# A change to a kernel

A Trainium2 kernel in Tile for eight cores. Each change is traced through the code before it is run; then its result is given, and at the end why.

## The inputs

From the reference program:

~~~python
D_MODEL = 1024
BATCH = 1
SEQ = 512
DEPTH = 1
NORM_EPS = 1e-6
D_FF = 2816
ATTN_HEAD_DIM = 64
ATTN_HEADS_PER_GROUP = 4
ATTN_GROUPS = ((128, 1), (512, 4), (2048, 16))
N_ATTN_GROUPS = 3
ATTN_WIDTH = N_ATTN_GROUPS * ATTN_HEADS_PER_GROUP * ATTN_HEAD_DIM
ATTN_OUT_WIDTH = ATTN_HEADS_PER_GROUP * ATTN_HEAD_DIM
ROPE_THETA = 500000.0
ROPE_DIM = ATTN_HEAD_DIM // 4
RWKV_HEAD_DIM = 64
RWKV_WIDTH = D_MODEL
RWKV_HEADS = RWKV_WIDTH // RWKV_HEAD_DIM
DECAY_LORA = 64
ICLR_LORA = 64
GATE_LORA = 160
RWKV_GN_EPS = 64e-5
RWKV_STREAM = 3 * RWKV_WIDTH + DECAY_LORA + ICLR_LORA + GATE_LORA
IN_COLS = 3 * ATTN_WIDTH + RWKV_STREAM + 2 * D_MODEL
kernel_name = 'hybrid_dilated_attn_rwkv7_macaron'
_drawn_inputs = setup_float32
def setup_float32(seed: int = 0) -> dict:
    key = jax.random.key(0)
    ks = iter(jax.random.split(key, 40))
    f32 = jnp.float32
    def nrm(shape, scale):
        return jax.random.normal(next(ks), shape, f32) * scale
    def gain(shape):
        return 1.0 + 0.05 * jax.random.normal(next(ks), shape, f32)
    L, D, F = DEPTH, D_MODEL, D_FF
    RW, H, N = RWKV_WIDTH, RWKV_HEADS, RWKV_HEAD_DIM
    return {
        'x': nrm((BATCH, SEQ, D), 1.0),
        'ffn1_norm': gain((L, D)),
        'ffn1_w_gate': nrm((L, D, F), D ** -0.5),
        'ffn1_w_up': nrm((L, D, F), D ** -0.5),
        'ffn1_w_down': nrm((L, F, D), F ** -0.5),
        'mix_norm': gain((L, D)),
        'w_in': nrm((L, D, IN_COLS), D ** -0.5),
        'gate_bias': nrm((L, 2 * D), 0.1),
        'attn_w_up': nrm((L, ATTN_OUT_WIDTH, D), ATTN_OUT_WIDTH ** -0.5),
        'rwkv_mu': jax.random.uniform(next(ks), (L, RWKV_STREAM), f32),
        'rwkv_w0': jax.random.uniform(next(ks), (L, RW), f32, -6.0, -1.0),
        'rwkv_w2': nrm((L, DECAY_LORA, RW), 0.1 * DECAY_LORA ** -0.5),
        'rwkv_a0': nrm((L, RW), 0.1),
        'rwkv_a2': nrm((L, ICLR_LORA, RW), 0.1 * ICLR_LORA ** -0.5),
        'rwkv_g2': nrm((L, GATE_LORA, RW), GATE_LORA ** -0.5),
        'rwkv_k_k': 0.85 + 0.05 * jax.random.normal(next(ks), (L, RW), f32),
        'rwkv_k_a': gain((L, RW)),
        'rwkv_r_k': nrm((L, H, N), 0.1),
        'rwkv_ln_w': gain((L, RW)),
        'rwkv_ln_b': nrm((L, RW), 0.02),
        'rwkv_w_out': nrm((L, RW, D), RW ** -0.5),
        'w_o': nrm((L, D, D), D ** -0.5),
        'ffn2_norm': gain((L, D)),
        'ffn2_w_gate': nrm((L, D, F), D ** -0.5),
        'ffn2_w_up': nrm((L, D, F), D ** -0.5),
        'ffn2_w_down': nrm((L, F, D), F ** -0.5),
        'final_norm': gain((D,)),
    }
def setup_float32(seed=0):
    import zlib
    import numpy as np
    out = dict(_drawn_inputs(seed))
    spreads = {}
    factors = {'gate_bias': 4.987,
     'rwkv_w2': 8.0,
     'rwkv_a0': 4.375,
     'rwkv_a2': 4.751,
     'rwkv_k_k': 4.424,
     'rwkv_k_a': 3.643,
     'rwkv_ln_w': 4.351,
     'rwkv_ln_b': 8.0,
     'ffn2_norm': 2.961}
    for name, (base, spread) in spreads.items():
        noise = np.random.default_rng([zlib.crc32(name.encode()), seed]).standard_normal(out[name].shape)
        drawn = base * np.exp(spread * noise) if base else spread * noise
        out[name] = jnp.asarray(drawn.astype(out[name].dtype))
    for name, factor in factors.items():
        out[name] = (out[name] * factor).astype(out[name].dtype)
    return out
def setup_inputs():
    return {k: jnp.asarray(v).astype(jnp.bfloat16) for k, v in setup_float32(0).items()}
~~~

## The kernel

This version passes the check below. Parts that the changes do not touch are left out, as marked.

~~~python
import numpy as np
import concourse.bass as bass
from concourse import mybir
FP = mybir.dt.float32
BF = mybir.dt.bfloat16
AF = mybir.ActivationFunctionType
OP = mybir.AluOpType
ALL = ("core_a", "core_b", "hbm")
GROUPS = [list(range(8))]
DBG_NAMES = []
DBG = False
S, D, F = 512, 1024, 2816
FC = F // 8
EPS = 1e-6
GN_EPS = 64e-5
EXPM05 = float(np.exp(-0.5))
PIECES = ((0, 128), (128, 128), (256, 96))
C_R, C_K, C_V, C_L, C_G = 2304, 3328, 4352, 5376, 5664
def input_shard_spec():
    col3 = (None, None, ALL)
    row2 = (None, ALL)
    return {
        "ffn1_w_gate": col3, "ffn1_w_up": col3, "ffn1_w_down": col3,
        "ffn2_w_gate": col3, "ffn2_w_up": col3, "ffn2_w_down": col3,
        "attn_w_up": col3, "rwkv_w2": col3, "rwkv_a2": col3, "rwkv_g2": col3,
        "rwkv_w_out": col3, "w_o": col3,
        "rwkv_w0": row2, "rwkv_a0": row2, "rwkv_k_k": row2, "rwkv_k_a": row2,
        "rwkv_ln_w": row2, "rwkv_ln_b": row2, "mix_norm": row2, "ffn2_norm": row2,
        "rwkv_r_k": (None, ALL, None), "final_norm": (ALL,),
    }
def _bf16(a):
    import ml_dtypes
    return np.ascontiguousarray(a).astype(ml_dtypes.bfloat16)
def _constants():
# ... lines 35 to 51 left out
    P, J = pl[:, None], i64[None, :]
# ... lines 53 to 68 left out
    def rope(pos):
        ang = pos[None, :].astype(np.float64) * inv[:, None]
        c = np.ones((64, len(pos)))
        s = np.zeros((64, len(pos)))
        c[0:8] = c[8:16] = np.cos(ang)
        s[0:8] = s[8:16] = np.sin(ang)
        return np.concatenate([c, c], 0), np.concatenate([s, s], 0)
# ... lines 76 to 94 left out
def kernel(tc, ins, outs):
    nc = tc.nc
    V, A, T, G, SP = nc.vector, nc.scalar, nc.tensor, nc.gpsimd, nc.sync
# ... lines 98 to 101 left out
    HS = (slice(0, 64), slice(64, 128))
    PAT = "R p f -> S p R f"
    LNEXP = "natural_log_exp_and_others"
    def dbg(name, ap):
        if DBG:
            t = nc.dram_tensor("dbg_" + name, list(ap.shape), ap.dtype)
            DBG_NAMES.append("dbg_" + name)
            SP.dma_start(out=t[tuple(slice(None) for _ in ap.shape)], in_=ap)
    ET = mybir.EngineType
    def after(inst, *others, sync=False):
        cls = mybir.DependencyClass.Sync if sync else mybir.DependencyClass.NoSync
        for o in others:
            tc.add_manual_dep(inst.ins, o.ins.name, mybir.DependencyInfo(cls, mybir.DependencyReason.SCHED_ONLY), reason="order")
        return inst
    from contextlib import ExitStack
    with ExitStack() as es:
        sb = es.enter_context(tc.sbuf_pool(name="sb", bufs=1))
        wk = es.enter_context(tc.sbuf_pool(name="wk", bufs=2))
        ps = es.enter_context(tc.psum_pool(name="ps", bufs=1))
        pcur = [sb]
        def st(shape, dt, name, tag=None, pool=None):
            return (pool or pcur[0]).tile(shape, dt, name=name, tag=tag or name)
        def scope(name):
            return tc.sbuf_pool(name=name, bufs=1, reuse_waits="tile")
        def pj(shape=(128, 512), dt=FP):
            return ps.tile(list(shape), dt, name="pj", tag="pj", bufs=3)
        def pkk(shape=(128, 512), dt=FP):
            return ps.tile(list(shape), dt, name="pkk", tag="pkk", bufs=1)
        def ph(H, shape=(128, 512), dt=FP):
            return ps.tile(list(shape), dt, name=f"ph{H}", tag=f"ph{H}", bufs=2)
# ... lines 132 to 136 left out
        half_g = G.snap(pidg % 2)
# ... lines 138 to 157 left out
        def vload(names, ap, n=128):
            i = len(vidx)
            for q, nm in enumerate(names):
                vidx[nm] = i + q
            G.dma_start(out=vrow[i:i + len(names), 0:n], in_=ap)
# ... lines 163 to 170 left out
        def load_down(name, src, pool, deps=None):
            w = st([128, 3, 8, 128], BF, name, pool=pool)
            v = src.rearrange("(r f) d -> f r d", r=8)
            for i, (o, n) in enumerate(PIECES):
                d = SP.dma_start(out=w[0:n, i, :, :], in_=v[o:o + n, :, :])
                if deps:
                    after(d, *deps, sync=True)
            return w
        wd1 = load_down("wd1", ins["ffn1_w_down"][0], p1p)
        cm = st([128, main_np.shape[1]], BF, "cm")
        def K(name):
            o, n = offs[name]
            return cm[:, o:o + n]
        win = ins["w_in"][0].rearrange("(k p) c -> p k c", p=128)
        w_lora = st([128, 8, 288], BF, "w_lora")
# ... lines 186 to 188 left out
        def mm(out, lhsT, rhs, start=True, stop=True):
            return T.matmul(out, lhsT=lhsT, rhs=rhs, start=start, stop=stop)
# ... lines 191 to 193 left out
        def rsqrt(out, in_, ei, scale=1.0):
            a = A.activation(out, in_, AF.Ln, scale=scale, bias=eps[0:in_.shape[0], ei:ei + 1])
            b = A.activation(out, out, AF.Exp, scale=-0.5)
            return a, b
        def coll(bufs, sems):
            return tc.collective(replica_groups=GROUPS, shared_outs=bufs, sems=sems)
        def send(cc, sem, out, in_, pat=PAT):
            inc = cc.remote_dma_broadcast_einops(out, in_, remote_sem=sem, repeat=pat)
            cc.wait_inc(sem, inc, acquire=[out])
# ... lines 203 to 214 left out
        for t in range(4):
            junk = wk.tile([128, 1024], BF, name="junk", tag="b2k", bufs=2)
# ... lines 217 to 229 left out
        def token_scales():
            for q in range(2):
                mm(pr1[:], onesf[:], dg[:, q].rearrange("p a b -> p (a b)"), q == 0, q == 1)
            V.tensor_copy(rsb1[:], pr1[:])
        def ffn_hidden(cc, sems, halls, h, wgu, rsb, tag, first, mid=None):
            sit = iter(sems)
            for i, (o, n) in enumerate(PIECES):
                pg, pu = pj(), pj()
                PH = ((pg, o), (pu, FC + o))
# ... lines 239 to 250 left out
                sg = wk.tile([128, 512], BF, name="sg", tag="sg")
                hid = wk.tile([128, 512], BF, name="hid" + tag, tag=f"hid{i}", bufs=1)
                gs = wk.tile([128, 512], FP, name="gs", tag="f32", bufs=2)
# ... lines 254 to 266 left out
        def send_ss(cc, sem, x, ssall, n=512):
            sq = wk.tile([128, 512], BF, name="sq", tag="sq")
            pq = ph(1, [1, 512])
            sso = wk.tile([1, 512], BF, name="sso", tag="sso", bufs=1)
            hv = [slice(c0, c0 + 256) for c0 in range(0, n, 256)]
            for c in hv:
                A.activation(sq[:, c], x[:, c], AF.Square)
                mm(pq[0:1, c], ones_c[:], sq[:, c])
            for c in hv:
                last = V.tensor_copy(sso[:, c], pq[0:1, c])
            send(cc, sem, ssall, sso[:, 0:n], "R p f -> S (R p) f")
            return last
        def token_rs(ssall, out, n=512):
            pb = ph(0)
            mm(pb[:, 0:n], ones16[:], ssall[:, 0:n])
            t = wk.tile([128, 512], FP, name="lnrs", tag="f32", bufs=2)
            a = A.activation(t[:, 0:n], pb[:, 0:n], AF.Ln, bias=eps[:, 0:1])
            return pb, (a, A.activation(out, t[:, 0:n], AF.Exp, scale=-0.5))
        xall = st([128, 8, 512], BF, "xall")
# ... lines 286 to 290 left out
        vd = st([128, 8], FP, "vd")
        def vc(name, n=128):
            i = vidx[name]
            return vec[0:n, i:i + 1]
        with coll([h[:] for h in halls] + [xall[:], ssall[:]], 7) as cc:
# ... lines 296 to 306 left out
            for i, nm in enumerate(("rwkv_w0", "rwkv_a0", "rwkv_k_a")):
                V.tensor_scalar(vd[:, i:i + 1], vc(nm), 0.5, None, OP.mult)
            V.tensor_scalar(vd[:, 3:4], vc("rwkv_k_a"), -0.5, 1.0, OP.mult, OP.add)
            V.tensor_scalar(vd[:, 4:5], vc("gbA"), 0.5, None, OP.mult)
            V.tensor_scalar(vd[:, 5:6], vc("gbR"), 0.5, None, OP.mult)
            V.tensor_scalar(vd[:, 6:7], vc("mix_norm"), 0.5, None, OP.mult)
            V.tensor_scalar(vd[:, 7:8], vc("ffn2_norm"), 0.5, None, OP.mult)
            xog = st([128, 512], FP, "xog", pool=p1p)
            V.tensor_scalar(xog[:], xoT[:], vc("mix_norm"), None, OP.mult)
            om = st([128, 8], FP, "om", pool=sb)
            for i, nm in enumerate(("mu_r", "mu_v", "mu_l1", "mu_l2", "mu_l0", "mu_k")):
                V.tensor_scalar(om[:, i:i + 1], vc(nm), -1.0, 1.0, OP.mult, OP.add)
            pds = [ph(0, [128, 256]) for _ in range(2)]
            for grp in ((0, 1), (2,)):
                for H in range(2):
# ... lines 322 to 326 left out
            for H in range(2):
                hs = slice(H * 256, (H + 1) * 256)
                f = [lambda: V.scalar_tensor_tensor(xg[:, hs], pds[H][:], vd[:, 6:7], xog[:, hs], OP.mult, OP.add),
                     lambda: V.scalar_tensor_tensor(x1[:, hs], pds[H][:], 0.5, xoT[:, hs], OP.mult, OP.add)]
                for g_ in f if H == 0 else f[::-1]:
                    g_()
                send(cc, cc.sems[4 + H], xall[:, :, hs], xg[:, hs])
            dbg("x1", x1[:])
            ssi = send_ss(cc, cc.sems[6], x1, ssall[:])
        def late(out, in_):
            after(SP.dma_start(out=out, in_=in_), ssi, sync=True)
# ... lines 338 to 341 left out
        def load_at(sls):
            for sl, (part, g) in sls:
                late(w_at[:, :, sl, :], win[:, :, bass.ds(j_sp * 64 + part * 768 + g * 256, 64)])
        slots = list(enumerate(((1, 0), (2, 0), (0, 1), (0, 2), (1, 1), (1, 2), (2, 1), (2, 2), (0, 0))))
        late(cm[:], cmain_d[:, :])
        cpc = st([128, pc_np.shape[2]], BF, "cpc")
        late(cpc[:, 0:512], cpc_d[bass.ds(half_sp, 1), :, 0:512].rearrange("a p f -> (a p) f"))
        load_at(slots[:2])
        g2 = st([128, 2, 128], BF, "g2")
        late(g2[:, 0, :], ins["rwkv_g2"][0][0:128, :])
        late(g2[0:32, 1, :], ins["rwkv_g2"][0][128:160, :])
        load_at(slots[2:])
        late(cpc[:, 512:], cpc_d[bass.ds(half_sp, 1), :, 512:].rearrange("a p f -> (a p) f"))
        w_g = st([128, 2, 8, 128], BF, "w_g")
        for i in range(2):
            late(w_g[:, i], win[:, :, bass.ds(pid * 128 + C_G + i * 1024, 128)])
        w_up = st([64, 4, 128], BF, "w_up")
        late(w_up[:], ins["attn_w_up"][0].rearrange("(j p) c -> p j c", p=64))
# ... lines 360 to 371 left out
        x2g = st([128, 512], BF, "x2g")
        x2all = xall
        mall = st([128, 8, 512], BF, "mall")
        ss2all = [st([8, 256], BF, f"ss2all{q}") for q in range(2)]
# ... lines 376 to 379 left out
        atall = st([64, 8, 256], BF, "atall")
        oall = st([128, 8, 512], BF, "oall")
        rsbh = st([128, 512], BF, "rsbh")
        def proj(wfn, n=128, rhs=None, out=None, src=None):
            p = pj() if out is None else out
            for k in range(8):
                mm(p[0:n, :] if out is None else p, wfn(k), src[:, k, :] if rhs is None else rhs(k), k == 0, k == 7)
            return p
        c3 = lambda ap: ap.rearrange("p (m i) -> p m i", i=64)
        rmask = st([128, 8, 64], BF, "rmask")
        G.memset(rmask[:], 1.0)
# ... lines 391 to 395 left out
        blkr = st([128, 128], BF, "blkr")
        G.tensor_scalar(blkr[:], blk, vc("r_k"), None, OP.mult)
        tha = st([128, 512], BF, "tha")
        cs = st([128, 512], FP, "cs")
# ... lines 400 to 407 left out
        def raw(p, wfn, H):
            for k in range(8):
                r = mm(p[:, H * 256:(H + 1) * 256], wfn(k), xall[:, k, H * 256:(H + 1) * 256], k == 0, k == 7)
            return r
        WL, WK, WR, WV = (lambda k: w_lora[:, k, 0:128]), (lambda k: w_rkv[:, 0, k, :]), (lambda k: w_rkv[:, 1, k, :]), (lambda k: w_rkv[:, 2, k, :])
        ml, mk_, mr, mv = vc("mu_l0"), vc("mu_k"), vc("mu_r"), vc("mu_v")
        ol, ok_, or_, ov = om[:, 4:5], om[:, 5:6], om[:, 0:1], om[:, 1:2]
        mae = tc.manual_schedule(engines={ET.Activation, ET.DVE, ET.Pool})
        mae.__enter__()
        HB = (slice(0, 256), slice(256, 512))
        rz = st([128, 512], BF, "rz")
        vz = st([128, 512], BF, "vz")
        cosp, sinp = cpc[:, 0:256], cpc[:, 256:512]
        rsq = st([128, 256], BF, "rsq")
        cosr = st([128, 256], BF, "cosr")
        sinr = st([128, 256], BF, "sinr")
        def zs(p, z, cut=False):
            for c in (HB if cut else (slice(0, 512),)):
                V.tensor_tensor(z[:, c], p[:, c], rsbh[:, c], OP.mult)
        def mix_a(q, z, omc, mu, n=128):
            V.tensor_scalar(oall[0:n, q, :], z[0:n, :], omc, None, OP.mult)
            V.tensor_scalar(oall[0:n, q + 1, :], z[0:n, :], mu, None, OP.mult)
        def mix_b(e, q, o, n=128):
            e.tensor_copy(o[0:n, 0:1], oall[0:n, q, 0:1])
            e.tensor_tensor(o[0:n, 1:512], oall[0:n, q, 1:512], oall[0:n, q + 1, 0:511], OP.add)
        def mix(q, z, o, omc, mu):
            mix_a(q, z, omc, mu)
            mix_b(V, q, o)
        zl0 = st([128, 512], BF, "zl0")
        kz = st([128, 512], BF, "kz")
        zr = [wk.tile([128, 512], BF, name="zr", tag="zr", bufs=3) for _ in range(3)]
        p_l, p_k, p_r = pj(), pj(), pj()
        raw(p_l, WL, 0)
        raw(p_k, WK, 0)
        token_rs(ssall, rsbh[:])
        A.preload_act_table_set("exp_and_others")
        raw(p_l, WL, 1)
        zs(p_l, zr[0], True)
        mix(0, zr[0], zl0, ol, ml)
        raw(p_k, WK, 1)
        A.activation(zl0[0:64, :], zl0[0:64, :], AF.Tanh)
        raw(p_r, WR, 0)
        pu_ = ph(0)
        mm(pu_[:], w2[0:64, :], zl0[0:64, :])
        pa_ = ph(1)
        mm(pa_[:], w2[64:128, :], zl0[64:128, :])
        thw = wk.tile([128, 512], FP, name="thw", tag="f32", bufs=2)
        A.activation(thw[:], pu_[:], AF.Tanh, scale=0.5, bias=vd[:, 0:1])
        A.activation(tha[:], pa_[:], AF.Tanh, scale=0.5, bias=vd[:, 1:2])
        A.preload_act_table_set(LNEXP)
        zs(p_k, zr[1])
        mix(2, zr[1], kz, ok_, mk_)
        raw(p_r, WR, 1)
        kk = wk.tile([128, 512], BF, name="kk", tag="kk", bufs=1)
        ksq = wk.tile([128, 512], BF, name="ksq", tag="sq")
        V.tensor_scalar(kk[:], kz[:], vc("rwkv_k_k"), None, OP.mult)
        V.tensor_tensor(ksq[:], kk[:], kk[:], OP.mult)
        lw = wk.tile([128, 512], FP, name="lw", tag="f32", bufs=2)
        V.tensor_scalar(lw[:], thw[:], 1.0, -0.5 * EXPM05, OP.add, OP.mult)
        rm = rmask[:].rearrange("p a b -> p (a b)")
        def scan(H):
            V.tensor_tensor_scan(cs[:, HB[H]], rm[:, HB[H]], lw[:, HB[H]], 0.0, OP.mult, OP.add)
        p_v = pj()
        raw(p_v, WV, 0)
        pk = ph(0)
        mm(pk[:], blk, ksq[:])
        raw(p_v, WV, 1)
        inv = wk.tile([128, 512], FP, name="inv", tag="inv", bufs=1)
        invh = wk.tile([128, 512], BF, name="invh", tag="d", bufs=2)
        nak = wk.tile([128, 512], BF, name="nak", tag="d", bufs=2)
        scan(0)
        V.tensor_scalar(inv[:, HB[0]], pk[:, HB[0]], 1e-24, None, OP.max)
        G.tensor_scalar(nak[:], tha[:], -0.5, -0.5, OP.mult, OP.add)
        G.tensor_scalar(kf[:], tha[:], vd[:, 2:3], vd[:, 3:4], OP.mult, OP.add)
        G.tensor_tensor(kf[:], kf[:], kz[:], OP.mult)
        for H in range(2):
# ... lines 484 to 487 left out
            if H == 0:
                V.tensor_scalar(inv[:, HB[1]], pk[:, HB[1]], 1e-24, None, OP.max)
                scan(1)
                zs(p_r, zr[2])
                mix_a(4, zr[2], or_, mr)
                mix_b(G, 4, rz)
        A.activation(pc[:], c3(cs[:])[:, :, 63], AF.Exp)
        for H in range(2):
# ... lines 496 to 500 left out
        def b4(name, n=4, w=64):
            return K(name).unsqueeze(1).broadcast_to([128, n, w])
        def f4(ap):
            return ap.rearrange("p n h i -> p (n h) i")
        big, bigK, nat, ATs, cur, aoff, az, Wt = [{} for _ in range(8)]
        def tk(H, n, c):
            o = H * 256 + n * 128 + c * 64
            return slice(o, o + 64)
        def b4c(name, o, w, n=2):
            return K(name)[:, o:o + w].unsqueeze(1).broadcast_to([128, n, w])
        def stage_A(H):
            B = st([128, 2, 2, 2, 64], BF, f"big{H}")
            ATc = st([128, 2, 2, 64], BF, f"ATc{H}")
            T0 = st([128, 2, 2, 2, 64], BF, f"T0{H}")
            ps_ = [ph(H, [128, 2, 2, 64]) for _ in range(2)]
            for h in range(2):
                for n in range(2):
                    for c in range(2):
                        t = tk(H, n, c)
                        mm(ps_[h][HS[c], n, 0, :], at[HS[h], t], bt[HS[h], t])
                        mm(ps_[h][HS[c], n, 1, :], bt[HS[h], t], at[HS[h], t])
            return lambda: mask_A(H, B, ATc, T0, ps_)
        def mask_A(H, B, ATc, T0, ps_):
            for h in range(2):
                V.tensor_tensor(B[:, :, h].rearrange("p n a i -> p n (a i)"), ps_[h][:].rearrange("p n a i -> p n (a i)"), b4c("mab", 0, 128), OP.mult)
            big[H] = B
            V.tensor_tensor(f4(ATc[:]), B[:, :, :, 1, :].rearrange("p n h i -> p (n h) i"), b4("m4t"), OP.mult)
            V.tensor_tensor(f4(T0[:, 1]), f4(ATc[:]), b4("eye64"), OP.add)
            ATs[H] = ATc
            cur[H] = T0
        def stage_off(H, s):
            aoff[H, s] = st([128, 2, 2, 64], BF, f"aoff{H}{s}")
            G.tensor_tensor(f4(aoff[H, s][:]), big[H][:, :, :, 1, :].rearrange("p n h i -> p (n h) i"), b4(f"mk{s}"), OP.mult)
        def item_K(H, h):
            if h == 0:
                bigK[H] = st([128, 2, 2, 3, 64], BF, f"bigK{H}")
            p = pkk([128, 2, 3, 64])
            for n in range(2):
                for c in range(2):
                    t = tk(H, n, c)
                    mm(p[HS[c], n, 0, :], kt[HS[h], t], at[HS[h], t])
                    mm(p[HS[c], n, 1, :], kt[HS[h], t], rt[HS[h], t])
                    mm(p[HS[c], n, 2, :], bt[HS[h], t], rt[HS[h], t])
            V.tensor_tensor(bigK[H][:, :, h].rearrange("p n a i -> p n (a i)"), p[:].rearrange("p n a i -> p n (a i)"), b4c("mkr", 0, 192), OP.mult)
        def item_N(H, part):
            if part == 0:
                nat[H] = st([128, 4, 2, 128], BF, f"nat{H}")
            p = pkk([128, 2, 2, 128], BF)
            for q, src in enumerate(((bt, at), (kt, vz))[part]):
                for n in range(2):
                    o = H * 256 + n * 128
                    T.transpose(p[:, q, n, :], src[:, o:o + 128], ident)
            A.copy(nat[H][:, 2 * part:2 * part + 2], p[:])
        def item_Z(H):
            Z = st([128, 2, 2, 64], BF, f"Z{H}")
            p = pkk([128, 2, 2, 64])
            for n in range(2):
                for c in range(2):
                    for h in range(2):
                        mm(p[HS[c], n, h, :], bigK[H][HS[c], n, h, 0, :], nat[H][HS[c], 3, n, HS[h]])
            A.copy(Z[:], p[:])
            az[H] = Z
        def each(H, f):
            for n in range(2):
                for c in range(2):
                    for h in range(2):
                        f(n, c, h)
        def round_X(H, s):
            pX = ph(H, [128, 2, 2, 64])
            T_ = cur[H]
            if s == 1:
                each(H, lambda n, c, h: mm(pX[HS[c], n, h, :], ATs[H][HS[c], n, h, :], big[H][HS[c], n, h, 0, :]))
            else:
                each(H, lambda n, c, h: mm(pX[HS[c], n, h, :], aoff[H, s][HS[c], n, h, :], T_[HS[c], 0, n, h, :]))
            X = wk.tile([128, 2, 2, 64], BF, name="X", tag=f"X{H}", bufs=2)
            V.tensor_tensor(f4(X[:]), f4(pX[:]), b4("eye64"), OP.add)
            return X
        def round_T(H, s, X):
            T_ = cur[H]
            last = s == 32
            pT = ph(H, [128, 2, 2, 2, 64])
            if not last:
                each(H, lambda n, c, h: mm(pT[HS[c], 0, n, h, :], T_[HS[c], 1, n, h, :], X[HS[c], n, h, :]))
            each(H, lambda n, c, h: mm(pT[HS[c], 1, n, h, :], X[HS[c], n, h, :], T_[HS[c], 1, n, h, :]))
            nT = wk.tile([128, 2, 2, 2, 64], BF, name="nT", tag=f"nT{H}", bufs=2)
            q = slice(1, 2) if last else slice(0, 2)
            A.copy(nT[:, q], pT[:, q])
            cur[H] = nT
        MT = st([128, 8, 64], BF, "MT")
        Np = st([128, 8, 64], FP, "Np")
        GT = st([128, 8, 64], BF, "GT")
        Y12 = st([128, 8, 64], BF, "Y12")
        Sst = st([128, 8, 64], BF, "Sst")
        def par(t, H, c):
            return t[:].rearrange("p (H n c) i -> p H n c i", H=2, c=2)[:, H, :, c, :]
        def stage_W(H):
            W = st([128, 2, 2, 2, 64], BF, f"W{H}")
            p = ph(H, [128, 2, 2, 2, 64])
            each(H, lambda n, c, h: mm(p[HS[c], 0, n, h, :], cur[H][HS[c], 1, n, h, :], nat[H][HS[c], 1, n, HS[h]]))
            each(H, lambda n, c, h: mm(p[HS[c], 1, n, h, :], cur[H][HS[c], 1, n, h, :], az[H][HS[c], n, h, :]))
            A.copy(W[:], p[:])
            Wt[H] = W
        def stage_M(H):
            W, N_ = Wt[H], nat[H]
            for c in range(2):
                p = ph(H, [128, 2, 2, 64])
                for n in range(2):
                    for h in range(2):
                        mm(p[HS[h], 0, n, :], W[HS[c], 0, n, h, :], N_[HS[c], 0, n, HS[h]])
                        mm(p[HS[h], 1, n, :], N_[HS[c], 0, n, HS[h]], W[HS[c], 1, n, h, :], True, False)
                        mm(p[HS[h], 1, n, :], N_[HS[c], 2, n, HS[h]], N_[HS[c], 3, n, HS[h]], False, True)
                V.tensor_tensor(par(MT, H, c), p[:, 0], b4("eye64", 2), OP.add)
                pcv = pc[:].rearrange("p (H n c) -> p H n c", H=2, c=2)[:, H, :, c]
                V.tensor_tensor(par(Np, H, c), p[:, 1], pcv.unsqueeze(2).broadcast_to([128, 2, 64]), OP.mult)
        def stage_G(H, c):
            W, N_ = Wt[H], nat[H]
            p = pkk([128, 2, 2, 64])
            for n in range(2):
                for h in range(2):
                    mm(p[HS[h], 0, n, :], W[HS[c], 0, n, h, :], bigK[H][HS[c], n, h, 2, :])
                    mm(p[HS[h], 1, n, :], W[HS[c], 1, n, h, :], bigK[H][HS[c], n, h, 2, :], True, False)
                    mm(p[HS[h], 1, n, :], N_[HS[c], 3, n, HS[h]], bigK[H][HS[c], n, h, 1, :], False, True)
            V.tensor_tensor(par(GT, H, c), p[:, 0], rt[:].rearrange("p (H n c i) -> p H n c i", H=2, c=2, i=64)[:, H, :, c, :], OP.add)
            A.copy(par(Y12, H, c), p[:, 1])
        def state(m):
            if m == 0:
                V.tensor_copy(Sst[:, 1, :], Np[:, 0, :])
                return
            p = ph(m // 4, [128, 64])
            for h in range(2):
                mm(p[HS[h], :], MT[HS[h], m, :], Sst[HS[h], m, :])
            V.scalar_tensor_tensor(Sst[:, m + 1, :], p[:], pc[:, m:m + 1], Np[:, m, :], OP.mult, OP.add)
        orw = st([128, 512], BF, "orw")
        fillers = []
        def stage_Y(H):
            hs = HB[H]
            Yb = st([128, 4, 64], BF, f"Yb{H}")
            p = ph(H, [128, 4, 64])
            for q in range(4):
                m = H * 4 + q
                if m:
                    for h in range(2):
                        mm(p[HS[h], q, :], Sst[HS[h], m, :], GT[HS[h], m, :])
            q0 = 1 if H == 0 else 0
            V.tensor_tensor(Yb[:, q0:4], p[:, q0:4], Y12[:, H * 4 + q0:H * 4 + 4], OP.add)
            if H == 0:
                V.tensor_copy(Yb[:, 0], Y12[:, 0])
            yield
            pce = ph(H, [128, 256])
            mm(pce[:], K("cen"), Yb[:].rearrange("p m i -> p (m i)"))
            ysq = wk.tile([128, 256], BF, name="ysq", tag="ysq")
            A.activation(ysq[:], pce[:], AF.Square)
            yield
            pvv = ph(H, [128, 256])
            mm(pvv[:], K("blkm"), ysq[:])
            rst = wk.tile([128, 256], FP, name="rst", tag="rst")
            rsqrt(rst[:], pvv[:], 1)
            yield
            yn = wk.tile([128, 256], BF, name="yn", tag="yn")
            V.scalar_tensor_tensor(yn[:], pce[:], vc("rwkv_ln_w"), rst[:], OP.mult, OP.mult)
            V.tensor_tensor(yn[:], yn[:], bon[:, hs], OP.add)
            V.tensor_tensor(orw[:, hs], yn[:], gg[:, hs], OP.mult)
            send(cc, sems[H], oall[:, :, hs], orw[:, hs])
        bon = st([128, 512], BF, "bon")
        gg = st([128, 512], BF, "gg")
        ato = st([64, 256], BF, "ato")
        def projg(out, wfn, rhs):
            for q, k in enumerate(range(8)):
                mm(out, wfn(k), rhs(k), q == 0, q == 7)
                yield out.shape[-1] * 0.00052
        kv0 = st([128, 512], BF, "kv0")
        qk = st([128, 2, 256], BF, "qk")
        v12 = st([128, 256], BF, "v12")
        q0 = st([64, 256], BF, "q0")
        qkr = st([128, 512], BF, "qkr")
        q0r = st([64, 256], BF, "q0r")
        k0r = st([64, 512], BF, "k0r")
        v0n = st([128, 4, 64], BF, "v0n")
        v12n = st([128, 2, 128], BF, "v12n")
        amask = lambda rr: cpc[:, 512 + rr * 768:512 + (rr + 1) * 768]
        xv = xall[:].rearrange("p k (l r) -> p k l r", r=4)
        done = set()
        zls = {}
        vjobs = []
        def stream_p():
            xhr = lambda k: xall[:, k, :]
            xqr = lambda k: xv[:, k, :, bass.ds(half_t * 2, 2)].rearrange("p l r -> p r l")
            wsl = lambda a, b: (lambda k: w_at[:, k, a:b, :].rearrange("p a b -> p (a b)"))
            for i, (n, nm_, c0) in enumerate(((128, "mu_l1", 128), (32, "mu_l2", 256))):
                pz = pj()
                yield from projg(pz[0:n, :], lambda k: w_lora[:, k, c0:c0 + n], xhr)
                def job1(pz=pz, n=n, i=i, nm_=nm_):
                    zn = wk.tile([128, 512], BF, name="zn", tag="zr", bufs=3)
                    V.tensor_tensor(zn[0:n, :], pz[0:n, :], rsbh[0:n, :], OP.mult)
                    vjobs.append(lambda: mix_a(2 * i, zn, om[0:n, 2 + i:3 + i], vc(nm_, n), n))
                    vjobs.append(lambda: job2(n, i))
                def job2(n, i):
                    o = st([128, 512], BF, f"zl{i + 1}")
                    mix_b(V, 2 * i, o, n)
                    V.tensor_scalar(o[0:n, :], o[0:n, :], -80.0, None, OP.max)
                    zls[i] = o
                    done.add(f"zl{i}")
                vjobs.append(job1)
            pkv = pj()
            yield from projg(pkv[:], wsl(0, 2), xhr)
            def jkv():
                V.tensor_tensor(kv0[:], pkv[:], rsbh[:], OP.mult)
                done.add("kv0")
            vjobs.append(jkv)
            pqk = pj()
            yield from projg(pqk[:, 0:256], wsl(2, 4), xqr)
            yield from projg(pqk[:, 256:512], wsl(4, 6), xqr)
            A.copy(qk[:].rearrange("p a b -> p (a b)"), pqk[:])
            done.add("qk")
            pqv = pj()
            yield from projg(pqv[:, 0:256], wsl(6, 8), xqr)
            yield from projg(pqv[0:64, 256:512], wsl(8, 9), xqr)
            def jqv():
                V.tensor_tensor(v12[:], pqv[:, 0:256], rsq[:], OP.mult)
                V.tensor_copy(q0[:], pqv[0:64, 256:512])
                done.add("qkv")
            vjobs.append(jqv)
        def rope(x, xo_, n, N, cos, sin, two):
            v = (lambda ap: ap.rearrange("p (a b) -> p a b", a=2)) if two else (lambda ap: ap)
            G.tensor_tensor(v(xo_), v(x), cos, OP.mult)
            p = pj()
            mm(p[0:n, 0:N], K("perm")[0:n, 0:n], x)
            t = wk.tile([128, 512], BF, name="rp", tag="rp")
            V.tensor_tensor(v(t[0:n, 0:N]), v(p[0:n, 0:N]), sin, OP.mult)
            yield
            V.tensor_tensor(xo_, xo_, t[0:n, 0:N], OP.add)
        def stream_q():
            two = lambda ap: ap.unsqueeze(1).broadcast_to([128, 2, 256])
            r1 = rope(qk[:].rearrange("p a b -> p (a b)"), qkr[:], 128, 512, two(cosr[:]), two(sinr[:]), True)
            r2 = rope(q0[:], q0r[:], 64, 256, cosr[0:64], sinr[0:64], False)
            r3 = rope(kv0[0:64, :], k0r[:], 64, 512, K("cosn")[0:64], K("sinn")[0:64], False)
            while "kv0" not in done:
                yield
            yield
            next(r3)
            yield
            pv = pj([128, 4, 64], BF)
            for t in range(4):
                T.transpose(pv[:, t, :], kv0[64:128, t * 128:(t + 1) * 128], ident[64:128, 64:128])
            A.copy(v0n[:], pv[:])
            next(r3, None)
            while "qk" not in done:
                yield
            yield
            next(r1)
            yield
            next(r1, None)
            for g in range(2):
                G.tensor_copy(qz[HS[g], g, :], qkr[HS[g], 0:256])
            while "qkv" not in done:
                yield
            yield
            next(r2)
            yield
            pv = pj([128, 2, 128], BF)
            for t in range(2):
                T.transpose(pv[:, t, :], v12[:, t * 128:(t + 1) * 128], ident)
            A.copy(v12n[:], pv[:])
            next(r2, None)
            yield
            while "gn" not in done:
                yield
            s1 = pj()
            s0 = [pj(), pkk()]
            nm = [wk.tile([128, 8], FP, name="nm", tag="nm") for _ in range(2)]
            for rr in range(2):
                qs = slice(rr * 128, (rr + 1) * 128)
                s1r = s1[:, rr * 256:(rr + 1) * 256]
                mm(s1r, ident, amask(rr)[:, 512:768], True, False)
                for g in range(2):
                    mm(s1r[:, g * 128:(g + 1) * 128], qz[:, g, qs], qkr[:, 256 + rr * 128:256 + (rr + 1) * 128], False, g == 1)
                mm(s0[rr][:], ident, amask(rr)[:, 0:512], True, False)
                mm(s0[rr][:], q0r[:, qs], k0r[:], False, True)
                V.reduce_max(nm[rr][:, 1:2], s1r, axis=mybir.AxisListType.X)
                yield
                V.reduce_max(nm[rr][:, 0:1], s0[rr][:], axis=mybir.AxisListType.X)
                yield
            prs = []
            for rr in range(2):
                n_ = nm[rr]
                pr = wk.tile([128, 768], BF, name="pr", tag="pr")
                prs.append(pr)
                V.tensor_tensor(n_[:, 2:3], n_[:, 0:1], n_[:, 1:2], OP.max)
                V.tensor_scalar(n_[:, 2:3], n_[:, 2:3], -0.125, None, OP.mult)
                for q, (s_, o, w) in enumerate(((s0[rr][:], 0, 512), (s1[:, rr * 256:(rr + 1) * 256], 512, 256))):
                    A.activation(pr[:, o:o + w], s_, AF.Exp, scale=0.125, bias=n_[:, 2:3], accum_out=n_[:, 3 + q:4 + q])
                yield
            pps, prTs = [], []
            for rr in range(2):
                n_ = nm[rr]
                V.tensor_tensor(n_[:, 5:6], n_[:, 3:4], n_[:, 4:5], OP.add)
                V.reciprocal(n_[:, 6:7], n_[:, 5:6])
                V.tensor_scalar(prs[rr][:], prs[rr][:], n_[:, 6:7], None, OP.mult)
                yield
                pp = pj([128, 6, 128], BF)
                for t in range(6):
                    T.transpose(pp[:, t, :], prs[rr][:, t * 128:(t + 1) * 128], ident)
                prT = wk.tile([128, 6, 128], BF, name="prT", tag="prT")
                A.copy(prT[:], pp[:])
                prTs.append(prT)
            yield
            for rr in range(2):
                qs = slice(rr * 128, (rr + 1) * 128)
                pat = pj([64, 128])
                for t in range(6):
                    lv = v0n[:, t, :] if t < 4 else v12n[:, rr, (t - 4) * 64:(t - 3) * 64]
                    mm(pat[:], lv, prTs[rr][:, t, :], t == 0, t == 5)
                V.tensor_copy(ato[:, qs], pat[:])
                yield
            while "cc" not in done:
                yield
            send(cc, sems[2], atall[:], ato[:])
            done.add("att")
        def stream_z():
            for i, n in enumerate((128, 32)):
                while f"zl{i}" not in done:
                    yield
                yield
                ez = wk.tile([128, 512], FP, name="ez", tag="f32", bufs=2)
                z = zls[i]
                A.activation(ez[0:n, :], z[0:n, :], AF.Exp, scale=-1.0)
                yield
# ... lines 828 to 830 left out
                yield
            pg2 = pj()
            mm(pg2[:], g2[:, 0, :], zls[0][:], True, False)
            mm(pg2[:], g2[0:32, 1, :], zls[1][0:32, :], False, True)
            A.copy(gg[:], pg2[:])
            yield
            pbn = pj()
            mm(pbn[:], blkr[:], rk[:])
            V.tensor_tensor(bon[:], pbn[:], vz[:], OP.mult)
            V.tensor_scalar(bon[:], bon[:], vc("rwkv_ln_b"), None, OP.add)
            done.add("z")
        rk = st([128, 512], BF, "rk")
        def rk_():
            G.tensor_tensor(rk[:], rz[:], kf[:], OP.mult)
        sp_, sq_, sz_ = stream_p(), stream_q(), stream_z()
        credit = [0.0]
        def fill(us, q=True):
            if q:
                next(sz_, None)
                if vjobs:
                    vjobs.pop(0)()
                next(sq_, None)
            credit[0] += us
            while credit[0] > 0:
                c = next(sp_, None)
                if c is None:
                    credit[0] = 0.0
                    break
                credit[0] -= c
        fill(2.0, False)
        mA0 = stage_A(0)
        fill(0.5, False)
        mA1 = stage_A(1)
        mA0()
        stage_off(0, 4)
        SS = (1, 4, 8, 16, 32)
        fill(0.6, False)
        X0 = round_X(0, 1)
        mA1()
        stage_off(1, 4)
        def jv1():
            zv = wk.tile([128, 512], BF, name="zr", tag="zr", bufs=3)
            zs(p_v, zv)
            vjobs.insert(0, lambda: (mix_a(6, zv, ov, mv), mix_b(G, 6, vz)))
        vjobs.insert(0, jv1)
        item_N(0, 0)
        item_N(1, 0)
        for H, s_ in ((0, 8), (1, 8)):
            stage_off(H, s_)
        rsv = rsbh[:].rearrange("p (l r) -> p l r", r=4)[:, :, bass.ds(half_g * 2, 2)].rearrange("p l r -> p r l")
        done.add("rz")
        def job_rk():
            V.tensor_tensor(c3(rt[:]), c3(rz[:]), e1[:, :, 1:65], OP.mult)
            V.tensor_tensor(kt[:], kf[:], e2[:], OP.mult)
        def job_pool():
            for H, s_ in ((0, 16), (1, 16), (0, 32), (1, 32)):
                stage_off(H, s_)
            G.tensor_copy(rsq[:].rearrange("p (r l) -> p r l", r=2), rsv)
            G.tensor_tensor(cosr[:], cosp, rsq[:], OP.mult)
            G.tensor_tensor(sinr[:], sinp, rsq[:], OP.mult)
            done.add("rsq")
            rk_()
        jobs = iter([job_rk, lambda: item_K(0, 0), lambda: (item_K(0, 1), job_pool()), lambda: item_K(1, 0),
                     lambda: item_K(1, 1), lambda: item_N(0, 1), lambda: item_N(1, 1), lambda: item_Z(0), lambda: item_Z(1), lambda: None])
        for q, sr in enumerate(SS):
            round_T(0, sr, X0)
            X1 = round_X(1, sr)
            next(jobs)()
            fill(0.5)
            if q < 4:
                X0 = round_X(0, SS[q + 1])
            else:
                stage_W(0)
            round_T(1, sr, X1)
            next(jobs)()
            fill(0.5)
        cc2 = coll([oall[:], mall[:], atall[:], x2all[:], ss2all[0][:], ss2all[1][:]], 9)
        cc = cc2.__enter__()
        sems = list(cc.sems)
        done.add("cc")
        stage_M(0)
        state(0)
        fill(0.5)
        state(1)
        stage_W(1)
        fill(0.5)
        state(2)
        stage_M(1)
        fill(0.5)
        stage_G(0, 0)
        state(3)
        fill(0.5)
        stage_G(0, 1)
        state(4)
        y0 = stage_Y(0)
        next(y0)
        fill(0.3)
        stage_G(1, 0)
        state(5)
        next(y0)
        fill(0.3)
        stage_G(1, 1)
        state(6)
        next(y0)
        fill(0.2)
        y1 = stage_Y(1)
        next(y1)
        while "z" not in done:
            fill(0.4)
        next(y0, None)
        fill(0.2)
        next(y1)
        fill(0.2)
        next(y1)
        next(y1, None)
        done.add("gn")
        while "qkv" not in done:
            fill(0.5)
        gates = []
        for i in range(2):
            pgt = ph(i)
            for k in range(8):
                mm(pgt[:], w_g[:, i, k, :], xall[:, k, :], k == 0, k == 7)
                if k % 4 == 3:
                    next(sq_, None)
            gt = st([128, 512], BF, f"gate{i}")
            V.tensor_tensor(gt[:], pgt[:], rsbh[:], OP.mult)
            gates.append(gt)
        while "att" not in done:
            fill(0.5)
        A.preload_act_table_set("exp_and_others")
        for i in range(2):
            A.activation(gates[i][:], gates[i][:], AF.Tanh, scale=0.5, bias=vd[:, 4 + i:5 + i])
        x1h = st([128, 512], FP, "x1h")
        V.tensor_scalar(x1h[:], x1[:], vc("ffn2_norm"), None, OP.mult)
        pya = pj()
        for hh in range(2):
            for jj in range(4):
                mm(pya[:, hh * 256:(hh + 1) * 256], w_up[:, jj, :], atall[:, 2 * jj + hh, :], jj == 0, jj == 3)
        mA = st([128, 512], BF, "mA")
        V.scalar_tensor_tensor(
            mA[:].rearrange("p (l q) -> p q l", q=4), gates[0][:].rearrange("p (l q) -> p q l", q=4), 1.0,
            pya[:].rearrange("p (q l) -> p q l", q=4), OP.add, OP.mult)
        mg = st([128, 512], BF, "mg")
        for H in range(2):
            hs = slice(H * 256, (H + 1) * 256)
            pyr = ph(H, [128, 256])
            for k in range(8):
                mm(pyr[:], w_out[:, k, :], oall[:, k, hs], k == 0, k == 7)
            mR = wk.tile([128, 256], BF, name="mR", tag="mR")
            V.scalar_tensor_tensor(mR[:], gates[1][:, hs], 1.0, pyr[:], OP.add, OP.mult)
            V.tensor_tensor(mg[:, hs], mA[:, hs], mR[:], OP.add)
            send(cc, sems[3 + H], mall[:, :, hs], mg[:, hs])
        A.preload_act_table_set(LNEXP)
        pxs = []
        for H in range(2):
            px = ph(H, [128, 256])
            for k in range(8):
                mm(px[:], w_o[:, k, :], mall[:, k, HB[H]], k == 0, k == 7)
            pxs.append(px)
        for H in range(2):
            hs = HB[H]
# ... lines 993 to 1008 left out
        def token_scales2():
            H = next(rs_i)
            token_rs(ss2all[H], rsb2[:, H * 256:(H + 1) * 256], 256)
            if H == 1:
                A.preload_act_table_set("silu_and_others")
        if True:
            hid2 = ffn_hidden(cc, sems, halls, x2all, wgu2, rsb2, "b", False, mid=token_scales2)
        pf = [ph(q % 2, [128, 128]) for q in range(4)]
        for t in range(4):
            mm(pf[t][:], x2b[:, t * 128:(t + 1) * 128], K("ident2"), True, False)
        for i, (o, n) in enumerate(PIECES[:2]):
            for r in range(8):
                for t in range(4):
# ... lines 1022 to 1027 left out
        for t in range(4):
            for r in range(8):
                mm(pf[t][:], halls[2][0:n, r, t * 128:(t + 1) * 128], wd2[0:n, 2, r, :], False, r == 7)
            junk = wk.tile([128, 128], BF, name="fj", tag="fj")
# ... lines 1032 to 1049 left out
~~~

## The check

Each version is built for the chip and then run in the instruction-level simulator with its race detector on. The run must end, and the outputs must be finite and agree with the reference within bounds. A version can fail by a data race, a semaphore race, a deadlock, NaN or inf, wrong values, a read of memory that it has not written, or a refusal by the build. The simulator fills memory that was never written with NaN and refuses most reads of bytes that still belong to an earlier tile. Tile gives a tile its slot at its first write; tiles of one tag take their slots in the order in which the code first writes them, while other ready work may be reordered; a deadlock over slots is found when the kernel is built.

## Change 1, to the kernel above

~~~diff
--- before.py
+++ after.py
@@ -425,11 +425,13 @@
             for c in (HB if cut else (slice(0, 512),)):
                 V.tensor_tensor(z[:, c], p[:, c], rsbh[:, c], OP.mult)
         def mix_a(q, z, omc, mu, n=128):
-            V.tensor_scalar(oall[0:n, q, :], z[0:n, :], omc, None, OP.mult)
-            V.tensor_scalar(oall[0:n, q + 1, :], z[0:n, :], mu, None, OP.mult)
+            ab = oall[:, q:q + 2, :] if isinstance(q, int) else q
+            V.tensor_scalar(ab[0:n, 0, :], z[0:n, :], omc, None, OP.mult)
+            V.tensor_scalar(ab[0:n, 1, :], z[0:n, :], mu, None, OP.mult)
         def mix_b(e, q, o, n=128):
-            e.tensor_copy(o[0:n, 0:1], oall[0:n, q, 0:1])
-            e.tensor_tensor(o[0:n, 1:512], oall[0:n, q, 1:512], oall[0:n, q + 1, 0:511], OP.add)
+            ab = oall[:, q:q + 2, :] if isinstance(q, int) else q
+            e.tensor_copy(o[0:n, 0:1], ab[0:n, 0, 0:1])
+            e.tensor_tensor(o[0:n, 1:512], ab[0:n, 0, 1:512], ab[0:n, 1, 0:511], OP.add)
         def mix(q, z, o, omc, mu):
             mix_a(q, z, omc, mu)
             mix_b(V, q, o)
@@ -682,25 +684,11 @@
         done = set()
         zls = {}
         vjobs = []
+        gates = []
         def stream_p():
             xhr = lambda k: xall[:, k, :]
             xqr = lambda k: xv[:, k, :, bass.ds(half_t * 2, 2)].rearrange("p l r -> p r l")
             wsl = lambda a, b: (lambda k: w_at[:, k, a:b, :].rearrange("p a b -> p (a b)"))
-            for i, (n, nm_, c0) in enumerate(((128, "mu_l1", 128), (32, "mu_l2", 256))):
-                pz = pj()
-                yield from projg(pz[0:n, :], lambda k: w_lora[:, k, c0:c0 + n], xhr)
-                def job1(pz=pz, n=n, i=i, nm_=nm_):
-                    zn = wk.tile([128, 512], BF, name="zn", tag="zr", bufs=3)
-                    V.tensor_tensor(zn[0:n, :], pz[0:n, :], rsbh[0:n, :], OP.mult)
-                    vjobs.append(lambda: mix_a(2 * i, zn, om[0:n, 2 + i:3 + i], vc(nm_, n), n))
-                    vjobs.append(lambda: job2(n, i))
-                def job2(n, i):
-                    o = st([128, 512], BF, f"zl{i + 1}")
-                    mix_b(V, 2 * i, o, n)
-                    V.tensor_scalar(o[0:n, :], o[0:n, :], -80.0, None, OP.max)
-                    zls[i] = o
-                    done.add(f"zl{i}")
-                vjobs.append(job1)
             pkv = pj()
             yield from projg(pkv[:], wsl(0, 2), xhr)
             def jkv():
@@ -720,6 +708,38 @@
                 V.tensor_copy(q0[:], pqv[0:64, 256:512])
                 done.add("qkv")
             vjobs.append(jqv)
+            for i, (n, nm_, c0) in enumerate(((128, "mu_l1", 128), (32, "mu_l2", 256))):
+                if "want" in done:
+                    done.add("open")
+                    while "want" in done:
+                        yield -1
+                pz = pj()
+                yield from projg(pz[0:n, :], lambda k: w_lora[:, k, c0:c0 + n], xhr)
+                def job1(pz=pz, n=n, i=i, nm_=nm_):
+                    zn = wk.tile([128, 512], BF, name="zn", tag="zr", bufs=3)
+                    V.tensor_tensor(zn[0:n, :], pz[0:n, :], rsbh[0:n, :], OP.mult)
+                    zab = wk.tile([128, 2, 512], BF, name="zab", tag="f32", bufs=2)
+                    vjobs.append(lambda: mix_a(zab[:], zn, om[0:n, 2 + i:3 + i], vc(nm_, n), n))
+                    vjobs.append(lambda: job2(n, i, zab[:]))
+                def job2(n, i, zab):
+                    o = st([128, 512], BF, f"zl{i + 1}")
+                    mix_b(V, zab, o, n)
+                    V.tensor_scalar(o[0:n, :], o[0:n, :], -80.0, None, OP.max)
+                    zls[i] = o
+                    done.add(f"zl{i}")
+                vjobs.append(job1)
+            for i in range(2):
+                if "want" in done:
+                    done.add("open")
+                    while "want" in done:
+                        yield -1
+                pgt = pj()
+                yield from projg(pgt[:], lambda k: w_g[:, i, k, :], xhr)
+                def jg(pgt=pgt):
+                    gt = st([128, 512], BF, f"gate{len(gates)}")
+                    V.tensor_tensor(gt[:], pgt[:], rsbh[:], OP.mult)
+                    gates.append(gt)
+                vjobs.append(jg)
         def rope(x, xo_, n, N, cos, sin, two):
             v = (lambda ap: ap.rearrange("p (a b) -> p a b", a=2)) if two else (lambda ap: ap)
             G.tensor_tensor(v(xo_), v(x), cos, OP.mult)
@@ -754,7 +774,6 @@
                 G.tensor_copy(qz[HS[g], g, :], qkr[HS[g], 0:256])
             while "qkv" not in done:
                 yield
-            yield
             next(r2)
             yield
             pv = pj([128, 2, 128], BF)
@@ -762,11 +781,11 @@
                 T.transpose(pv[:, t, :], v12[:, t * 128:(t + 1) * 128], ident)
             A.copy(v12n[:], pv[:])
             next(r2, None)
-            yield
-            while "gn" not in done:
+            done.add("want")
+            while "open" not in done:
                 yield
             s1 = pj()
-            s0 = [pj(), pkk()]
+            s0 = [pj(), pj()]
             nm = [wk.tile([128, 8], FP, name="nm", tag="nm") for _ in range(2)]
             for rr in range(2):
                 qs = slice(rr * 128, (rr + 1) * 128)
@@ -789,6 +808,8 @@
                 V.tensor_scalar(n_[:, 2:3], n_[:, 2:3], -0.125, None, OP.mult)
                 for q, (s_, o, w) in enumerate(((s0[rr][:], 0, 512), (s1[:, rr * 256:(rr + 1) * 256], 512, 256))):
                     A.activation(pr[:, o:o + w], s_, AF.Exp, scale=0.125, bias=n_[:, 2:3], accum_out=n_[:, 3 + q:4 + q])
+                if rr:
+                    done.discard("want")
                 yield
             pps, prTs = [], []
             for rr in range(2):
@@ -856,6 +877,9 @@
                 if c is None:
                     credit[0] = 0.0
                     break
+                if c < 0:
+                    credit[0] = 0.0
+                    break
                 credit[0] -= c
         fill(2.0, False)
         mA0 = stage_A(0)
@@ -875,20 +899,19 @@
         vjobs.insert(0, jv1)
         item_N(0, 0)
         item_N(1, 0)
+        rsv = rsbh[:].rearrange("p (l r) -> p l r", r=4)[:, :, bass.ds(half_g * 2, 2)].rearrange("p l r -> p r l")
+        done.add("rz")
+        G.tensor_copy(rsq[:].rearrange("p (r l) -> p r l", r=2), rsv)
+        G.tensor_tensor(cosr[:], cosp, rsq[:], OP.mult)
         for H, s_ in ((0, 8), (1, 8)):
             stage_off(H, s_)
-        rsv = rsbh[:].rearrange("p (l r) -> p l r", r=4)[:, :, bass.ds(half_g * 2, 2)].rearrange("p l r -> p r l")
-        done.add("rz")
+        G.tensor_tensor(sinr[:], sinp, rsq[:], OP.mult)
         def job_rk():
             V.tensor_tensor(c3(rt[:]), c3(rz[:]), e1[:, :, 1:65], OP.mult)
             V.tensor_tensor(kt[:], kf[:], e2[:], OP.mult)
         def job_pool():
             for H, s_ in ((0, 16), (1, 16), (0, 32), (1, 32)):
                 stage_off(H, s_)
-            G.tensor_copy(rsq[:].rearrange("p (r l) -> p r l", r=2), rsv)
-            G.tensor_tensor(cosr[:], cosp, rsq[:], OP.mult)
-            G.tensor_tensor(sinr[:], sinp, rsq[:], OP.mult)
-            done.add("rsq")
             rk_()
         jobs = iter([job_rk, lambda: item_K(0, 0), lambda: (item_K(0, 1), job_pool()), lambda: item_K(1, 0),
                      lambda: item_K(1, 1), lambda: item_N(0, 1), lambda: item_N(1, 1), lambda: item_Z(0), lambda: item_Z(1), lambda: None])
@@ -909,31 +932,31 @@
         sems = list(cc.sems)
         done.add("cc")
         stage_M(0)
+        stage_W(1)
         state(0)
-        fill(0.5)
+        fill(0.3)
         state(1)
-        stage_W(1)
-        fill(0.5)
+        stage_M(1)
         state(2)
-        stage_M(1)
-        fill(0.5)
+        fill(0.3)
         stage_G(0, 0)
         state(3)
-        fill(0.5)
+        fill(0.3)
         stage_G(0, 1)
         state(4)
-        y0 = stage_Y(0)
-        next(y0)
         fill(0.3)
         stage_G(1, 0)
         state(5)
+        y0 = stage_Y(0)
         next(y0)
-        fill(0.3)
         stage_G(1, 1)
         state(6)
+        fill(0.3)
         next(y0)
-        fill(0.2)
         y1 = stage_Y(1)
+        next(y1)
+        fill(0.3)
+        next(y0)
         next(y1)
         while "z" not in done:
             fill(0.4)
@@ -941,22 +964,8 @@
         fill(0.2)
         next(y1)
         fill(0.2)
-        next(y1)
         next(y1, None)
-        done.add("gn")
-        while "qkv" not in done:
-            fill(0.5)
-        gates = []
-        for i in range(2):
-            pgt = ph(i)
-            for k in range(8):
-                mm(pgt[:], w_g[:, i, k, :], xall[:, k, :], k == 0, k == 7)
-                if k % 4 == 3:
-                    next(sq_, None)
-            gt = st([128, 512], BF, f"gate{i}")
-            V.tensor_tensor(gt[:], pgt[:], rsbh[:], OP.mult)
-            gates.append(gt)
-        while "att" not in done:
+        while "att" not in done or len(gates) < 2:
             fill(0.5)
         A.preload_act_table_set("exp_and_others")
         for i in range(2):
~~~

### Trace

1. Hunks in diff order.
 - `mix_a`/`mix_b`: `q` may be an int (a view of `oall`) or an AP.
 - `gates = []` moves up.
 - `stream_p`: the order becomes kv, qk, qv, then two LoRA projections (`zab`, tag "f32", bufs 2), then two gate projections on `pj`. Each of these last four is preceded by a "want"/"open" test that may `yield -1`.
 - `stream_q`: two `yield`s go, "gn" becomes "open", `s0[1]` moves from `pkk` to `pj`, and "want" is dropped after the second exp.
 - `fill` breaks on a negative cost.
 - `rsq`, `cosr`, `sinr` are emitted earlier on Pool, and "rsq" is dropped.
 - `stage_W(1)`, `stage_M(1)` and the `y0`/`y1` steps are reordered; the old gate loop is deleted.

2. `mix_a(0..6, ...)` with an int gives `oall[:, q:q+2, :]`, then `[0:n, 0, :]` and `[0:n, 1, :]`: the same bytes as before. With `zab[:]`, shape [128, 2, 512], the same indices fit. For n=32, rows 0 to 31 are written and rows 0 to 31 are read. `zab` is 2*512*2 = 2048 bytes, equal to the "f32" tile of 512 fp32, so the tag does not grow.

3. Can the handshake hang? `stream_q` needs "open", which is set only if "want" exists when `stream_p` reaches one of four tests. Costs are 0.266 per 512-wide matmul and 0.133 per 256-wide one. The first three fills give 3.1 us: pkv's 8 matmuls (2.13) and 8 of pqk's 16 (3.195). `jkv` is queued, then `jv1` goes in front.
 - Fill 1 (3.6): `jv1`, which queues its mix. Fill 2 (4.1): that mix. Fill 3 (4.6): `jkv`, "kv0"; `stream_p` copies qk and starts pqv.
 - Fill 4: r3 starts. Fill 5: v0n. Fill 6: r1 starts. Fill 7 (6.6): r1 ends; pqv ends at 6.39, `jqv` is queued and pz of i=0 starts, with "want" still absent.
 - Fill 8 (7.1): `jqv`, "qkv", `next(r2)`. Fill 9 (7.6): v12n, "want". Fill 10 (8.1): seven of pz's eight matmuls.
 - Fill 11 (the first 0.3): the eighth. Fill 12: `job1` of i=0 is queued, the i=1 test sees "want", "open" is set, and -1 is yielded; `fill` zeroes the credit and breaks.
 So "want" precedes the test and the loop does not hang there.

4. Do three score tiles on a 3-slot tag deadlock? PSUM is 3+1+2+2 = 8 banks. Fill 13 first emits `job1` (the reader of pz), then `s1` and `s0[0]`. Fill 14 emits `mix_a` and the second maximum. Fill 15 emits `job2` and then `s1`'s second half and `s0[1]`. Every earlier `pj` tile (pqv, rope tiles, pv, pz) has its reader emitted before `s1`, so all three slots can be freed.

5. Does another `pj` get in between and block ACT ahead of the exps? `pg2` in `stream_z` would: `A.copy(gg[:], pg2[:])` would wait for a slot held by `s1`/`s0`, whose Exp would follow on ACT under the manual schedule. It needs `zl1`, however, and `zl1` needs the i=1 projection, stalled until "want" is dropped. Fill 16: `stream_z` leaves the `zl0` wait. Fill 17: its Exp, and row 0's Exps. Fill 18: row 1's Exps, `done.discard("want")`, and only then does `stream_p` take a `pj` for i=1. The stall closes this.

6. After resumption: pz of i=1 runs through fill 22. `pp` appears in fills 20 and 21, each copied at once, and `pat` in fills 22 and 23, each copied at once. Gate 0 starts in fill 23; `job1` of i=1 runs in fill 24, where att is also sent. `mix_a` and `job2` are fills 25 and 26, and `zl1` is seen in fill 27. `pg2` comes about fill 30, beside one or two gate tiles whose reader jobs are popped in order. At most three tiles are live, and no reader is held behind its own successor. "z" follows about fill 31.

7. Termination: `while "att" not in done or len(gates) < 2`. "att" is set in fill 24. `stream_p`'s final `next` queues the last `jg` and returns None; the next fill pops it. `gates` is in order 0, 1 because the jobs are queued in order, matching `vd[:, 4 + i]`.

8. The "f32" tag: `zab` of i=0 is first written in fill 14 and last read in fill 15; `ez` in fill 17; the second `zab` in fill 25; the second `ez` in fill 28. Each predecessor's printed readers come earlier in the code. The left-out lines 828 to 830 are the rest of `ez`'s use and are not judged. Tag "zr" (3): `zv`'s readers end in fill 2, well before `zn`.

9. `oall` is in `cc2`'s shared outputs, so LoRA scratch written there after entry would meet incoming rows. All int mixes (0, 2, 4, 6) are emitted by fill 2, before `coll`; the later ones use `zab`. No clash remains.

10. `x2all = xall` is also shared, and the i=1 LoRA and gate matmuls read `xall` after entry. Can a peer overwrite it? The `mall` exchange needs this core's `mg`, computed from `gates`; its `orw` needs `gg`, from `zl1`. Peers' px matmuls read all of `mall`, ahead of x2. Thus those xall reads are behind the data that peers need. The exact x2 send is left out.

11. Order of heavy stages: `stage_W(1)` needs `cur[1]`, `nat[1]`, `az[1]`; `item_Z(1)` is the ninth of ten jobs and `round_T(1, 32)` is past. `stage_M(1)` follows `stage_W(1)`. `stage_Y(0)` needs `Sst` 1 to 3 and `GT` of H=0, both emitted. `stage_Y(1)` follows state(6), which writes `Sst[:, 7]`. Both generators have three yields: y0 gets three steps plus the final one, y1 two plus one plus the final one. Both sends are reached, after "z".

12. ph banks: y0 holds pce across the wait for "z" in ph0, with pvv in the other slot; y1 holds pce in ph1. No other ph0 or ph1 tile is requested meanwhile, since the gates moved to `pj`.

13. Pool operands: `rsv` is defined before `rsq`; `rsq`, `cosr`, `sinr` precede r1 (fill 6) and `jqv` (fill 8). They are SBUF only, consistent with the Trainium skill's PSUM page, which bars GpSimd from PSUM. No printed line tests "rsq" or "gn" any more.

14. The att send now precedes the two oall sends, with its own `sems[2]`; every core issues the same order and att depends on neither oall send. Where `wait_inc` blocks is not printed, but each core's send precedes its wait.

15. No fault was found. The riskiest access is `s0[1]` in the third `pj` slot, closed by the `while "want" in done: yield -1` stall. The residual risk lies in the left-out lines and slot ordering. The forecast is a pass.

Verdict before the run: it passes the check (chance of passing: 87 in 100).

### Result

The version passed the check.

## Why change 1 passed

A near version failed with a data race:

~~~text
concourse.bass_interp.WorkerRaceCondition: Worker process crashed during simulation: 2 (exit code 1), 3 (exit code 1), 5 (exit code 1), 6 (exit code 1), 7 (exit code 1), 8 (exit code 1)
Worker 2 raised bass_rust.RaceCondition: Multi-core race on oall_515: prior op issued by core 1, current op issued by core 0 (detected on core 1)
WRITE(oall_515) without proper synchronization with prior op READ(oall_515) which is core 1 DVE instruction #148, but this WRITE is only synchronized with core 1 DVE instructions through #120.
Prior Instruction I-1467 : DVE TensorCopy out=[dt.bfloat16@zl1_1466_set:[[512, 128], [1, 1]]] in=[dt.bfloat16@oall_515_set:[[4096, 128], [1, 1]]]  layer=timed_kernel
[cut]
~~~

From that version to this one:

~~~diff
--- before.py
+++ after.py
@@ -426,9 +426,11 @@
                 V.tensor_tensor(z[:, c], p[:, c], rsbh[:, c], OP.mult)
         def mix_a(q, z, omc, mu, n=128):
-            V.tensor_scalar(oall[0:n, q, :], z[0:n, :], omc, None, OP.mult)
-            V.tensor_scalar(oall[0:n, q + 1, :], z[0:n, :], mu, None, OP.mult)
+            ab = oall[:, q:q + 2, :] if isinstance(q, int) else q
+            V.tensor_scalar(ab[0:n, 0, :], z[0:n, :], omc, None, OP.mult)
+            V.tensor_scalar(ab[0:n, 1, :], z[0:n, :], mu, None, OP.mult)
         def mix_b(e, q, o, n=128):
-            e.tensor_copy(o[0:n, 0:1], oall[0:n, q, 0:1])
-            e.tensor_tensor(o[0:n, 1:512], oall[0:n, q, 1:512], oall[0:n, q + 1, 0:511], OP.add)
+            ab = oall[:, q:q + 2, :] if isinstance(q, int) else q
+            e.tensor_copy(o[0:n, 0:1], ab[0:n, 0, 0:1])
+            e.tensor_tensor(o[0:n, 1:512], ab[0:n, 0, 1:512], ab[0:n, 1, 0:511], OP.add)
         def mix(q, z, o, omc, mu):
             mix_a(q, z, omc, mu)
@@ -717,9 +719,10 @@
                     zn = wk.tile([128, 512], BF, name="zn", tag="zr", bufs=3)
                     V.tensor_tensor(zn[0:n, :], pz[0:n, :], rsbh[0:n, :], OP.mult)
-                    vjobs.append(lambda: mix_a(2 * i, zn, om[0:n, 2 + i:3 + i], vc(nm_, n), n))
-                    vjobs.append(lambda: job2(n, i))
-                def job2(n, i):
+                    zab = wk.tile([128, 2, 512], BF, name="zab", tag="f32", bufs=2)
+                    vjobs.append(lambda: mix_a(zab[:], zn, om[0:n, 2 + i:3 + i], vc(nm_, n), n))
+                    vjobs.append(lambda: job2(n, i, zab[:]))
+                def job2(n, i, zab):
                     o = st([128, 512], BF, f"zl{i + 1}")
-                    mix_b(V, 2 * i, o, n)
+                    mix_b(V, zab, o, n)
                     V.tensor_scalar(o[0:n, :], o[0:n, :], -80.0, None, OP.max)
                     zls[i] = o
~~~

The likeliest place to break was the scratch behind `zl1`. `oall` is listed in `coll([oall[:], mall[:], ...], 9)`, and peers push `orw` into it.

The change moves the LoRA projections behind kv, qk and qv. `job1`, `mix_a` and `job2` for i=0 therefore run in the 13th to 15th queue-popping fills, and only ten precede `coll`. In the original kernel the projections led `stream_p`, and the last `job2` fell in the 8th fill, before entry.

`zab = wk.tile([128, 2, 512], BF, name="zab", tag="f32", bufs=2)` moves the late scratch to a private tile. The integer mixes left in `oall` are all emitted by fill 2.

The near version kept `mix_b(V, 2 * i, o, n)`. Its message names that `tensor_copy` into `zl1` (I-1467, core 1 DVE #148), reading `oall`, against a WRITE issued by core 0 and ordered only through DVE #120. The write is likely a peer's `send(cc, sems[H], oall[:, :, hs], orw[:, hs])`; the message does not print it.

The deciding rule comes from the message: a remote write must be ordered after the receiver's earlier reads. That collective entry supplies this order for earlier accesses is likely; its code is not printed.

On a chip. No chip run of this version is shown, and a pass in the simulator leaves that open.

The trace in hindsight. The forecast was right. Step 9 decided it: it closed the `oall` danger with "the later ones use `zab`", and the near version shows that danger was real. Recounted, ten queue-popping fills precede entry and the i=0 scratch comes after, as steps 3 and 4 have it.

Step 15 ranked `s0[1]` above `oall`, though only the latter has a failing run behind it.

Step 8 (lines 828 to 830) and step 10 (the x2 send) rested partly on left-out lines. Step 14's doubt about `wait_inc` is settled by its rule: as `send` calls it here, it executes nothing, and later accesses of the acquired buffers wait. The pass settles, for the simulator, the doubts over `pj` slots and the handshake.

To carry over. When a change delays work past a collective's entry, check whether its scratch lies in one of that collective's shared outputs: a peer's push there need not be ordered after the late local accesses.
